# Layer-1 pooling mixer: input evacuation and group-output scaling moved to the Scalar engine, group-product PSUM banks reassigned, modulation products spread over three tiles

A Trainium2 kernel in raw Bass, reviewed for correctness before it was run.

## The reference

~~~python
import jax, jax.numpy as jnp
from jax import lax
import numpy as np
D_MODEL = 1024
BATCH = 1
SEQ = 256
DEPTH = 2
GRID_W = 64
CTX_LEN = 256
N_MIXERS = 3
MOD_CHUNKS = 6
NORM_EPS = 1e-6
SGU_CHUNK = 128
SGU_WIDTH = 2 * D_MODEL
SGU_GROUPS = 8
SGU_GROUP_DIM = SGU_WIDTH // SGU_GROUPS
POOL_WINDOWS = (2, 4, 8, 16)
POOL_WIDTH = D_MODEL
POOL_GROUPS = len(POOL_WINDOWS)
POOL_GROUP_DIM = POOL_WIDTH // POOL_GROUPS
HEAD_DIM = 128
N_Q_HEADS = D_MODEL // HEAD_DIM
N_KV_HEADS = 2
Q_PER_KV = N_Q_HEADS // N_KV_HEADS
AXIS_DIM = HEAD_DIM // 2
ROPE_THETA = 10000.0
ATTN_BLOCK = 128
PEER_HEADS = 8
PEER_KEYS = 128
PEER_EXPERTS = PEER_KEYS * PEER_KEYS
PEER_TOPK = 16
PEER_QDIM = 256
PEER_HALF = PEER_QDIM // 2
PEER_CHUNK = 128
kernel_name = 'hybrid_diffusion_sgu_pool_gqa_peer'
def _rmsnorm(x, gain):
    xf = x.astype(jnp.float32)
    y = xf * lax.rsqrt(jnp.mean(xf * xf, axis=-1, keepdims=True) + NORM_EPS)
    return (y * gain.astype(jnp.float32)).astype(x.dtype)
def _modulate(x, gain, shift, scale):
    return _rmsnorm(x, gain) * (1 + scale) + shift
def _gelu(x):
    return jax.nn.gelu(x, approximate=False)
def _sgu_mixer(h, w_in, v_gain, w_s, b_s, w_out):
    bsz, length, _ = h.shape
    z = _gelu(h @ w_in)
    u, v = z[..., :SGU_WIDTH], z[..., SGU_WIDTH:]
    v = _rmsnorm(v, v_gain).reshape(bsz, length // SGU_CHUNK, SGU_CHUNK, SGU_GROUPS, SGU_GROUP_DIM)
    sv = jnp.einsum('gpq,bnqgd->bnpgd', w_s, v) + b_s.T[:, :, None]
    return (u * sv.reshape(bsz, length, SGU_WIDTH)) @ w_out
def _pool_mixer(h, w_in, w_grp, scale, w_out):
    bsz, length, _ = h.shape
    z = (h @ w_in).astype(jnp.float32).reshape(bsz, length, POOL_GROUPS, POOL_GROUP_DIM)
    cs = jnp.concatenate([jnp.zeros_like(z[:, :1]), jnp.cumsum(z, axis=1)], axis=1)
    t = jnp.arange(length)[:, None]
    half = jnp.array(POOL_WINDOWS, dtype=jnp.int32)[None, :] // 2
    lo = jnp.clip(t - half, 0, length)
    hi = jnp.clip(t + half, 0, length)
    gidx = jnp.arange(POOL_GROUPS)[None, :]
    cnt = (hi - lo).astype(jnp.float32)[None, :, :, None]
    pooled = (cs[:, hi, gidx] - cs[:, lo, gidx]) / cnt - z
    y = jnp.einsum('blgc,gcd->blgd', pooled, w_grp.astype(jnp.float32)).reshape(bsz, length, POOL_WIDTH)
    y = (y * scale.astype(jnp.float32)).astype(h.dtype)
    return y @ w_out
def _axial_rope_tables(length):
    rows = length // GRID_W
    r, col = jnp.meshgrid(jnp.arange(rows), jnp.arange(GRID_W), indexing='ij')
    pos = jnp.stack([r.reshape(-1), col.reshape(-1)], axis=-1).astype(jnp.float32)
    freqs = ROPE_THETA ** (-jnp.arange(0, AXIS_DIM, 2, dtype=jnp.float32) / AXIS_DIM)
    ang = pos[:, :, None] * freqs
    return jnp.cos(ang), jnp.sin(ang)
def _apply_axial_rope(x, cos, sin):
    xf = x.astype(jnp.float32).reshape(*x.shape[:-1], 2, AXIS_DIM)
    x1, x2 = xf[..., :AXIS_DIM // 2], xf[..., AXIS_DIM // 2:]
    c = cos[None, :, None]
    s = sin[None, :, None]
    out = jnp.concatenate([x1 * c - x2 * s, x2 * c + x1 * s], axis=-1)
    return out.reshape(x.shape).astype(x.dtype)
def _attend(q, k, v):
    s = jnp.einsum('bqhgd,bkhd->bhgqk', q, k).astype(jnp.float32) * (HEAD_DIM ** -0.5)
    p = jax.nn.softmax(s, axis=-1).astype(v.dtype)
    return jnp.einsum('bhgqk,bkhd->bqhgd', p, v)
def _attn_mixer(h_lat, h_ctx, w_qkv, q_gain, k_gain, w_o, need_ctx):
    def project(h):
        b, l, _ = h.shape
        qkv = h @ w_qkv
        nq, nk = N_Q_HEADS * HEAD_DIM, N_KV_HEADS * HEAD_DIM
        q = _rmsnorm(qkv[..., :nq].reshape(b, l, N_Q_HEADS, HEAD_DIM), q_gain)
        k = _rmsnorm(qkv[..., nq:nq + nk].reshape(b, l, N_KV_HEADS, HEAD_DIM), k_gain)
        v = qkv[..., nq + nk:].reshape(b, l, N_KV_HEADS, HEAD_DIM)
        return q, k, v
    bsz, length, _ = h_lat.shape
    ctx_len = h_ctx.shape[1]
    q_lat, k_lat, v_lat = project(h_lat)
    q_ctx, k_ctx, v_ctx = project(h_ctx)
    cos, sin = _axial_rope_tables(length)
    q_lat = _apply_axial_rope(q_lat, cos, sin).reshape(bsz, length, N_KV_HEADS, Q_PER_KV, HEAD_DIM)
    k_lat = _apply_axial_rope(k_lat, cos, sin)
    keys = jnp.concatenate([k_lat, k_ctx], axis=1)
    vals = jnp.concatenate([v_lat, v_ctx], axis=1)
    qb = q_lat.reshape(bsz, length // ATTN_BLOCK, ATTN_BLOCK, N_KV_HEADS, Q_PER_KV, HEAD_DIM).swapaxes(0, 1)
    o = lax.map(lambda blk: _attend(blk, keys, vals), qb)
    y_lat = o.swapaxes(0, 1).reshape(bsz, length, N_Q_HEADS * HEAD_DIM) @ w_o
    y_ctx = None
    if need_ctx:
        qc = q_ctx.reshape(bsz, ctx_len, N_KV_HEADS, Q_PER_KV, HEAD_DIM)
        y_ctx = _attend(qc, k_ctx, v_ctx).reshape(bsz, ctx_len, N_Q_HEADS * HEAD_DIM) @ w_o
    return y_lat, y_ctx
def _peer(h, w_q, k1, k2, u_tab, v_tab):
    n_tok = h.shape[0]
    q = (h @ w_q).reshape(n_tok, PEER_HEADS, PEER_QDIM)
    s1 = jnp.einsum('thd,hnd->thn', q[..., :PEER_HALF], k1).astype(jnp.float32)
    s2 = jnp.einsum('thd,hnd->thn', q[..., PEER_HALF:], k2).astype(jnp.float32)
    v1, i1 = lax.top_k(s1, PEER_TOPK)
    v2, i2 = lax.top_k(s2, PEER_TOPK)
    cand = (v1[..., :, None] + v2[..., None, :]).reshape(n_tok, PEER_HEADS, PEER_TOPK * PEER_TOPK)
    cidx = (i1[..., :, None] * PEER_KEYS + i2[..., None, :]).reshape(n_tok, PEER_HEADS, PEER_TOPK * PEER_TOPK)
    best, pos = lax.top_k(cand, PEER_TOPK)
    eidx = jnp.take_along_axis(cidx, pos, axis=-1)
    gate = jax.nn.softmax(best, axis=-1).astype(h.dtype)
    def block(args):
        hc, ic, gc = args
        act = jnp.einsum('chkd,cd->chk', jnp.take(u_tab, ic, axis=0), hc)
        return jnp.einsum('chk,chkd->cd', _gelu(act) * gc, jnp.take(v_tab, ic, axis=0))
    nb = n_tok // PEER_CHUNK
    out = lax.map(block, (h.reshape(nb, PEER_CHUNK, -1),
                          eidx.reshape(nb, PEER_CHUNK, PEER_HEADS, PEER_TOPK),
                          gate.reshape(nb, PEER_CHUNK, PEER_HEADS, PEER_TOPK)))
    return out.reshape(n_tok, -1)
def setup_inputs(seed: int = 0) -> dict:
    key = jax.random.key(seed)
    ks = iter(jax.random.split(key, 32))
    def nrm(shape, scale):
        return jax.random.normal(next(ks), shape, jnp.float32) * scale
    d = D_MODEL
    n_sgu = len(range(0, DEPTH, N_MIXERS))
    n_pool = len(range(1, DEPTH, N_MIXERS))
    n_attn = len(range(2, DEPTH, N_MIXERS))
    qkv_w = (N_Q_HEADS + 2 * N_KV_HEADS) * HEAD_DIM
    return {
        'x': nrm((BATCH, SEQ, d), 1.0),
        'c': nrm((BATCH, d), 1.0),
        'ctx': nrm((BATCH, CTX_LEN, d), 1.0),
        'c_ctx': nrm((d,), 1.0),
        'ada_w': nrm((DEPTH, d, MOD_CHUNKS * d), 0.5 * d ** -0.5),
        'ada_b': nrm((DEPTH, MOD_CHUNKS * d), 0.02),
        'norm1_g': 1.0 + nrm((DEPTH, d), 0.05),
        'norm2_g': 1.0 + nrm((DEPTH, d), 0.05),
        'sgu_w_in': nrm((n_sgu, d, 2 * SGU_WIDTH), d ** -0.5),
        'sgu_v_gain': 1.0 + nrm((n_sgu, SGU_WIDTH), 0.05),
        'sgu_w_s': nrm((n_sgu, SGU_GROUPS, SGU_CHUNK, SGU_CHUNK), SGU_CHUNK ** -0.5),
        'sgu_b_s': 1.0 + nrm((n_sgu, SGU_GROUPS, SGU_CHUNK), 0.05),
        'sgu_w_out': nrm((n_sgu, SGU_WIDTH, d), SGU_WIDTH ** -0.5),
        'pool_w_in': nrm((n_pool, d, POOL_WIDTH), d ** -0.5),
        'pool_w_grp': nrm((n_pool, POOL_GROUPS, POOL_GROUP_DIM, POOL_GROUP_DIM), POOL_GROUP_DIM ** -0.5),
        'pool_scale': 1.0 + nrm((n_pool, POOL_WIDTH), 0.05),
        'pool_w_out': nrm((n_pool, POOL_WIDTH, d), POOL_WIDTH ** -0.5),
        'attn_w_qkv': nrm((n_attn, d, qkv_w), d ** -0.5),
        'attn_q_gain': 1.0 + nrm((n_attn, HEAD_DIM), 0.05),
        'attn_k_gain': 1.0 + nrm((n_attn, HEAD_DIM), 0.05),
        'attn_w_o': nrm((n_attn, N_Q_HEADS * HEAD_DIM, d), (N_Q_HEADS * HEAD_DIM) ** -0.5),
        'peer_w_q': nrm((DEPTH, d, PEER_HEADS * PEER_QDIM), d ** -0.5),
        'peer_k1': nrm((DEPTH, PEER_HEADS, PEER_KEYS, PEER_HALF), PEER_HALF ** -0.5),
        'peer_k2': nrm((DEPTH, PEER_HEADS, PEER_KEYS, PEER_HALF), PEER_HALF ** -0.5),
        'peer_u': nrm((DEPTH, PEER_EXPERTS, d), d ** -0.5),
        'peer_v': nrm((DEPTH, PEER_EXPERTS, d), PEER_HEADS ** -0.5),
        'final_gain': 1.0 + nrm((d,), 0.05),
    }
def reference(x, c, ctx, c_ctx, ada_w, ada_b, norm1_g, norm2_g, sgu_w_in, sgu_v_gain, sgu_w_s, sgu_b_s,
              sgu_w_out, pool_w_in, pool_w_grp, pool_scale, pool_w_out, attn_w_qkv, attn_q_gain, attn_k_gain,
              attn_w_o, peer_w_q, peer_k1, peer_k2, peer_u, peer_v, final_gain):
    bsz, seq, d = x.shape
    ctx_len = ctx.shape[1]
    x_lat, x_ctx = x, ctx
    for i in range(DEPTH):
        kind, j = i % N_MIXERS, i // N_MIXERS
        need_ctx = i < DEPTH - 1
        mod_lat = jnp.split((jax.nn.silu(c) @ ada_w[i] + ada_b[i])[:, None, :], MOD_CHUNKS, axis=-1)
        mod_ctx = jnp.split((jax.nn.silu(c_ctx) @ ada_w[i] + ada_b[i])[None, None, :], MOD_CHUNKS, axis=-1)
        h_lat = _modulate(x_lat, norm1_g[i], mod_lat[0], mod_lat[1])
        h_ctx = _modulate(x_ctx, norm1_g[i], mod_ctx[0], mod_ctx[1]) if (need_ctx or kind == 2) else None
        y_ctx = None
        if kind == 0:
            y_lat = _sgu_mixer(h_lat, sgu_w_in[j], sgu_v_gain[j], sgu_w_s[j], sgu_b_s[j], sgu_w_out[j])
            if need_ctx:
                y_ctx = _sgu_mixer(h_ctx, sgu_w_in[j], sgu_v_gain[j], sgu_w_s[j], sgu_b_s[j], sgu_w_out[j])
        elif kind == 1:
            y_lat = _pool_mixer(h_lat, pool_w_in[j], pool_w_grp[j], pool_scale[j], pool_w_out[j])
            if need_ctx:
                y_ctx = _pool_mixer(h_ctx, pool_w_in[j], pool_w_grp[j], pool_scale[j], pool_w_out[j])
        else:
            y_lat, y_ctx = _attn_mixer(h_lat, h_ctx, attn_w_qkv[j], attn_q_gain[j], attn_k_gain[j],
                                       attn_w_o[j], need_ctx)
        x_lat = x_lat + mod_lat[2] * y_lat
        if need_ctx:
            x_ctx = x_ctx + mod_ctx[2] * y_ctx
        f_lat_in = _modulate(x_lat, norm2_g[i], mod_lat[3], mod_lat[4]).reshape(bsz * seq, d)
        if need_ctx:
            f_ctx_in = _modulate(x_ctx, norm2_g[i], mod_ctx[3], mod_ctx[4]).reshape(bsz * ctx_len, d)
            f = _peer(jnp.concatenate([f_lat_in, f_ctx_in], axis=0), peer_w_q[i], peer_k1[i], peer_k2[i],
                      peer_u[i], peer_v[i])
            f_lat = f[:bsz * seq]
            x_ctx = x_ctx + mod_ctx[5] * f[bsz * seq:].reshape(bsz, ctx_len, d)
        else:
            f_lat = _peer(f_lat_in, peer_w_q[i], peer_k1[i], peer_k2[i], peer_u[i], peer_v[i])
        x_lat = x_lat + mod_lat[5] * f_lat.reshape(bsz, seq, d)
    return _rmsnorm(x_lat, final_gain)
_drawn_inputs = setup_inputs
def setup_inputs(seed=0):
    import zlib
    import numpy as np
    out = dict(_drawn_inputs(seed))
    spreads = {}
    factors = {'norm2_g': 2.966, 'sgu_v_gain': 4.01, 'sgu_b_s': 4.168, 'pool_scale': 4.04}
    for name, (base, spread) in spreads.items():
        noise = np.random.default_rng([zlib.crc32(name.encode()), seed]).standard_normal(out[name].shape)
        drawn = base * np.exp(spread * noise) if base else spread * noise
        out[name] = __import__('jax').numpy.asarray(drawn.astype(out[name].dtype))
    for name, factor in factors.items():
        out[name] = (out[name] * factor).astype(out[name].dtype)
    return out
~~~

## The kernel before

This version passed the check below.

Parts that the change does not touch are left out, as marked.

~~~python
from contextlib import ExitStack
import concourse.bass as bass
import numpy as np
from concourse import mybir
P = 128
D = 1024
KT = D // P
T = 256
TT = T // P
LAYERS = 2
CHUNKS = 6
EPS = 1e-6
SGU_W = 2048
SGU_FT = SGU_W // P
SGU_G = 8
HEADS = 8
KEYS = 128
TOPK = 16
HK = HEADS * TOPK
PG = 4
PAD = 8
EXP_TILES = KEYS
RAW = 4
BANKS = 4
HALF = 512
BAND = KEYS // 2
GRP = 8
NGRP = T // GRP
PAIRS = NGRP // 2
POOL_ORDER = [6, 7, 4, 5, 2, 3, 0, 1]
STREAM = [("w_v", 0, 16), ("w_u", 0, 16), ("w_out", 0, 16), ("w_q", 0, 16), ("u", 0, EXP_TILES), ("v", 0, EXP_TILES),
          ("p_in", 1, 8), ("p_out", 1, 8), ("w_q", 1, 16), ("u", 1, EXP_TILES), ("v", 1, EXP_TILES)]
BASE = {}
TOTAL = 0
# ... lines 35 to 37 left out
def build(nc, xt_d, c_d, ada_d, adab_d, n1_d, n2_d, fg_d, w_in_d, vg_d, ws_d, bs_d, w_out_d, p_in_d, p_grp_d,
          ps_d, p_out_d, w_q_d, k1_d, k2_d, u_d, v_d, out_d):
    fp32, f32r, bf16, u32 = mybir.dt.float32, mybir.dt.float32r, mybir.dt.bfloat16, mybir.dt.uint32
    ALU, ACT, AX = mybir.AluOpType, mybir.ActivationFunctionType, mybir.AxisListType
# ... lines 42 to 49 left out
    with ctx:
        def sb(name, shape, dt=fp32, at=None):
            return (at or ctx).enter_context(nc.sbuf_tensor(name, shape, dt))
        def sem(name):
            return ctx.enter_context(nc.semaphore(name))
        XT = sb("XT", [P, KT, T])
# ... lines 56 to 100 left out
        with ExitStack() as mix:
            UV = sb("UV", [P, 32, T], at=mix)
# ... lines 103 to 110 left out
            Z = sb("Z", [P, KT, PAD + T + PAD], at=mix)
# ... lines 112 to 129 left out
        with ExitStack() as tk:
            sb("under_topk", [P, 80 * T], at=tk)
            S = sb("S", [P, TT, 2 * HEADS, KEYS], at=tk)
# ... lines 133 to 136 left out
            C = sb("C", [P, HEADS, TOPK * TOPK], at=tk)
            M = sb("M", [P, HK // 2, TOPK], bf16, at=tk)
# ... lines 139 to 143 left out
        with ExitStack() as rr:
            R = sb("R", [P, EXP_TILES, T], at=rr)
# ... lines 146 to 148 left out
        ring = [ctx.enter_context(nc.psum_tensor(f"ring{b}", [P, 512], fp32)) for b in range(BANKS)]
        O = [ctx.enter_context(nc.psum_tensor(f"O{b}", [P, 512], fp32)) for b in range(4)]
# ... lines 151 to 195 left out
        s_sel = sem("s_sel")
        s_selT = sem("s_selT")
        s_eq = sem("s_eq")
        s_one = sem("s_one")
        s_grid = sem("s_grid")
        s_gated = sem("s_gated")
        s_gH2 = sem("s_gH2")
        s_gL2 = sem("s_gL2")
        s_oc_a = sem("s_oc_a")
        s_oc_v = sem("s_oc_v")
        s_ot = sem("s_ot")
        s_pooled = sem("s_pooled")
        s_pg = sem("s_pg")
        s_late = sem("s_late")
        s_vstep = sem("s_vstep")
        s_out = sem("s_out")
        block = ctx.enter_context(nc.Block())
        def pool_bank(n):
            return O[n % 4]
        def score_bank(b, tt):
            return O[2 * (b % 2) + tt]
        def modcol(layer, chunk, j=0, n=KT):
            at = (layer * CHUNKS + chunk) * KT + j
            return mod[:, at:at + n]
        first_loads = [(csT[:, :], c_d), (adab[:, :], adab_d), (n1[:, :], n1_d)]
        small_loads = [(n2[:, :], n2_d), (fg[:, :], fg_d), (vg[:, :], vg_d), (ps[:, :], ps_d), (bs[:, :, :], bs_d),
                       (ws[:, :, :], ws_d)]
        FIRST, SMALL = 16 * len(first_loads), 16 * len(small_loads)
        NORMS = 2 * LAYERS + 1
        ADA_FRONT, ADA_U0, ADA_V0, ADA_U1 = 2 * KT, 5 * KT, 6 * KT, 11 * KT
        ADA_U = (ADA_U0, ADA_U1)
        ADA_END = 12 * KT
        ADA_SLOTS = tuple(s for s in range(12) if s % 3 < 2)
        ADA_W_V = tuple(t for t in range(16) if t % 4 < 3)
        ADA_W_OUT = (4, 5, 7, 8)
        V_LO, V_HI = BAND, 124
        W_V, W_U, W_OUT = BASE["w_v", 0], BASE["w_u", 0], BASE["w_out", 0]
        ACT_EVACS = 32
        ACT_PER_LAYER = 16 + EXP_TILES
        SEARCH = 48
        HALVES = (0, BASE["p_in", 1] - BASE["u", 0])
        BY_POOL = (BASE["u", 0], BASE["u", 1] - SEARCH)
        WHOLE = (BASE["u", 0] + SEARCH, BASE["u", 1] + SEARCH - (BASE["p_in", 1] - BASE["u", 0] - SEARCH))
        @block.sync
        def _(sp):
            def load(src, base, i, s, first=False):
                if not first:
                    sp.wait_ge(s_pe, 4 * i + (base + s - 3))
                tile = src[s] if first else src[ds(4 * i + s, 1)]
                sp.dma_start(raw[s % RAW][:, :], tile).then_inc(s_raw[s % RAW], 16)
# ... lines 246 to 275 left out
            for t in range(16):
                load(stream_dram["w_out", 0], W_OUT, t // 4, t % 4)
                if t in ADA_W_OUT:
                    if t == ADA_W_OUT[0]:
                        sp.wait_ge(s_gf, SGU_FT)
                    load_ada(ada_o, m)
                    m += 1
# ... lines 283 to 314 left out
        def _(pool):
# ... lines 316 to 319 left out
            pool.iota(iota[:, :], [[1, KEYS]], base=0, channel_multiplier=0,
                      allow_small_or_imprecise_dtypes=True).then_inc(s_const, 1)
            pool.wait_ge(s_const, 5)
            pool.affine_select(out=ident[:, :], in_=ident[:, :], compare_op=ALU.not_equal, fill=1.0, base=0,
                               pattern=[[-1, P]], channel_multiplier=1).then_inc(s_const, 1)
            def low_second(layer, base, i, s):
                pool.wait_ge(s_h, 4 * i + (base + s + 1))
                nc.gpsimd.tensor_tensor(wL[s % RAW][:, HALF:], raw[s % RAW][:, HALF:], wH[s % RAW][:, HALF:].bitcast(fp32),
                                        ALU.subtract).then_inc(s_l1, 1)
            pool.wait_ge(s_acc, ADA_FRONT)
            def low_whole(base, i, s):
                pool.wait_ge(s_h, 4 * i + (base + s + 1))
                nc.gpsimd.tensor_tensor(wL[s % RAW][:, :], raw[s % RAW][:, :], wH[s % RAW][:, :].bitcast(fp32),
                                        ALU.subtract).then_inc(s_low_p, 1)
            for layer in range(LAYERS):
                base, end = (0, BASE["p_in", 1])[layer], BASE["u", layer]
# ... lines 336 to 341 left out
                if layer == 0:
                    pool.wait_ge(s_acc, ADA_U1)
                    pool.dma_start(UV[:, 0:8, :], p_grp_d).then_inc(s_late, 16)
                    pool.wait_ge(s_pe, BASE["v", 0] + 116)
                    pool.dma_start(keys[:, 0], k1_d[1]).then_inc(s_late, 16)
                    pool.dma_start(keys[:, 1], k2_d[1]).then_inc(s_late, 16)
        @block.scalar
        def _(act):
            def split_high(base, i, s):
                act.wait_ge(s_raw[s % RAW], 16 * i + (base + s) // 4 * 16 + 16)
                nc.scalar.activation(wH[s % RAW][:, :], raw[s % RAW][:, :], ACT.Copy).then_inc(s_h, 1)
            def ahead(base, i, s):
                split_high(base, i, s + 3)
            def square(j):
                return nc.scalar.activation(sq[:, j, :], XT[:, j, :], ACT.Square).then_inc(s_sq, 1)
            def root(n):
                act.wait_ge(s_ms, n + 1)
                nc.scalar.activation(std[:, :], O[0][:, 0:T], ACT.Sqrt, bias=eps[:, :]).then_inc(s_std, 1)
            def norm(n):
# ... lines 361 to 365 left out
                if n < NORMS - 1:
                    for k in range(KT):
                        act.wait_ge(s_xn, KT * n + k + 1)
                        nc.scalar.activation(hH[:, k, :], sq[:, k, :], ACT.Identity,
                                             bias=modcol(n // 2, 3 * (n % 2), k, 1)).then_inc(s_hH, 1)
            def gated_high(f, count):
                act.wait_ge(s_gf, count)
                nc.scalar.activation(gH[:, f, :], UV[:, SGU_FT + f, :], ACT.Copy).then_inc(s_gH, 1)
            def warm():
                nc.scalar.activation(tick[:, 6:7], eps[:, :], ACT.Gelu)
# ... lines 376 to 386 left out
            for layer in range(LAYERS):
                if layer == 0:
                    warm()
                    with act.Fori(0, 16 // 4) as i:
                        for s in range(4):
                            ahead(W_V, i, s)
                            act.wait_ge(s_pe, 4 * i + (W_V + s + 1))
                            nc.scalar.activation(UV[:, ds(4 * i + (SGU_FT + s), 1), :], ring[s][:, 0:T], ACT.Gelu)\
                                .then_inc(s_bank_a, 1)
                    for t in range(16):
                        ahead(W_U, t // 4, t % 4)
                        act.wait_ge(s_pe, W_U + t + 1)
                        nc.scalar.activation(UV[:, t, :], ring[t % 4][:, 0:T], ACT.Gelu).then_inc(s_bank_a, 1)
                        if t < 8:
                            c, f = t // 4, t % 4
# ... lines 402 to 408 left out
                                .then_inc(s_vstd, 1)
                        if t > 10:
                            for f in (2 * (t - 11), 2 * (t - 11) + 1):
                                gated_high(f, f + 1)
                    for f in range(10, SGU_FT):
                        gated_high(f, f + 1)
                    act.wait_ge(s_small, SMALL)
                    warm_root()
                    for j in range(KT):
                        for kk in range(2):
                            ahead(W_OUT, j // 2, 2 * (j % 2) + kk)
                        if j:
                            act.wait_ge(s_bank_v, 4 + j)
                            square(j - 1)
                    act.wait_ge(s_bank_v, 4 + KT)
                    square(KT - 1)
                else:
                    base = BASE["p_in", 1]
                    for j in range(KT):
                        ahead(base, j // 4, j % 4)
                    warm_root()
                    for f in range(KT):
                        gated_high(f, SGU_FT + f + 1)
                    base = BASE["p_out", 1]
                    for j in range(KT):
                        ahead(base, j // 4, j % 4)
                        if j:
                            act.wait_ge(s_bank_v, 4 + 16 + j)
                            square(j - 1)
                    act.wait_ge(s_bank_v, 4 + 16 + KT)
                    square(KT - 1)
                norm(2 * layer + 1)
                with act.Fori(0, 16 // 4) as i:
                    for s in range(4):
                        ahead(BASE["w_q", layer], i, s)
                        act.wait_ge(s_pe, 4 * i + (BASE["w_q", layer] + s + 1))
                        nc.scalar.activation(UV[:, ds(4 * i + s, 1), :], ring[s][:, 0:T], ACT.Copy)\
                            .then_inc(s_bank_a, 1)
                def experts(lo, hi):
                    with act.Fori(lo // 4, hi // 4) as i:
                        for s in range(4):
                            ahead(BASE["u", layer], i, s)
                            act.wait_ge(s_pe, 4 * i + (BASE["u", layer] + s + 1))
                            nc.scalar.activation(R[:, ds(4 * i + s, 1), :], ring[s][:, 0:T], ACT.Gelu)\
                                .then_inc(s_bank_a, 1)
# ... lines 454 to 459 left out
                def gelu(i, s):
                    row = R[:, ds(4 * i + (BAND + s), 1), :]
                    nc.scalar.activation(row, row, ACT.Gelu).then_inc(s_bank_a, 1)
                def wide_experts(lo, hi):
                    with act.Fori(lo // 4, hi // 4) as i:
                        for s in range(4):
# ... lines 466 to 468 left out
                            if lo or s:
                                gelu(i, s - 1)
                            act.wait_ge(s_pe, 4 * i + (BASE["u", layer] + BAND + s + 1))
                            nc.scalar.activation(R[:, ds(4 * i + (BAND + s), 1), :], ring[s][:, T:2 * T], ACT.Copy)\
                                .then_inc(s_hl, 1)
# ... lines 474 to 479 left out
                def split_gated(i, s, first=False):
                    if not first:
                        act.wait_ge(s_pe, 4 * i + (BASE["v", layer] + s - 3))
                    nc.scalar.activation(gateH[s % 4][:, :], R[:, ds(4 * i + s, 1), :].rearrange("p a t -> p (a t)"),
                                         ACT.Copy).then_inc(s_gH2, 1)
                last = BAND // 4 - 1
                for s in range(4):
# ... lines 487 to 492 left out
                    ahead(BASE["u", layer] + BAND, last, s)
                    act.wait_ge(s_pe, BASE["u", layer] + BAND + 4 * last + s + 1)
                    nc.scalar.activation(R[:, BAND + 4 * last + s, :], ring[s][:, T:2 * T], ACT.Copy).then_inc(s_hl, 1)
                act.wait_ge(s_sum, BAND * (layer + 1))
                gelu(last, 3)
# ... lines 498 to 521 left out
                for tt in range(TT):
                    nc.scalar.activation(otok[:, tt, 0:512], O[2 * tt][:, :], ACT.Copy).then_inc(s_oc_a, 1)
                act.wait_ge(s_pe, base + EXP_TILES)
                nc.scalar.activation(otok[:, 1, 512:1024], O[3][:, :], ACT.Copy).then_inc(s_oc_a, 1)
                for j in range(KT):
                    act.wait_ge(s_res, KT * layer + j + 1)
# ... lines 528 to 530 left out
        def _(dve):
# ... lines 532 to 538 left out
            def low_first(base, i, s):
                dve.wait_ge(s_h, 4 * i + (base + s + 1))
                nc.vector.tensor_tensor(wL[s % RAW][:, 0:HALF], raw[s % RAW][:, 0:HALF],
                                        wH[s % RAW][:, 0:HALF].bitcast(fp32), ALU.subtract).then_inc(s_l0, 1)
            def low_tile(base, i, s):
                dve.wait_ge(s_h, 4 * i + (base + s + 1))
                nc.vector.tensor_tensor(wL[s % RAW][:, :], raw[s % RAW][:, :], wH[s % RAW][:, :].bitcast(fp32),
                                        ALU.subtract).then_inc(s_low, 1)
            def ahead(base, i, s):
                low_first(base, i, s + 2)
            def ahead_whole(base, i, s):
                low_tile(base, i, s + 2)
            def add_ada(sums, x, tile, m, k):
                a, w = sums[:, x, :], csT[:, k:k + 1]
                if k == 0:
                    nc.vector.tensor_scalar(a, tile[:, :], w, None, ALU.mult).then_inc(s_acc, 1)
                else:
                    dve.wait_ge(s_acc, m)
                    nc.vector.scalar_tensor_tensor(a, tile[:, :], w, a, ALU.mult, ALU.add).then_inc(s_acc, 1)
            def ada_front(m):
                dve.wait_ge(s_front[m], 16)
                add_ada(acc_f, m // KT, ada_f[m], m, m % KT)
            def ada_tile(place, sums, x, m):
                dve.wait_ge(s_ada[m % 4], 16 * ((m - ADA_FRONT) // 4 + 1))
                add_ada(sums, x, place[m % len(place)], m, m % KT)
# ... lines 564 to 585 left out
            def scaled(n, k):
                nc.vector.scalar_tensor_tensor(sq[:, k, :], XT[:, k, :], gs[:, n, k:k + 1], rstd[:, :], ALU.mult,
                                               ALU.mult).then_inc(s_xn, 1)
            def low_h(n, k):
                dve.wait_ge(s_hH, KT * n + k + 1)
                nc.vector.scalar_tensor_tensor(hL[:, k, :], sq[:, k, :], modcol(n // 2, 3 * (n % 2), k, 1),
                                               hH[:, k, :].bitcast(fp32), ALU.add, ALU.subtract).then_inc(s_hin, 1)
            def norm(n):
                inverse_root(n)
# ... lines 595 to 605 left out
                for k in range(KT):
                    low_h(n, k)
                    if k + 2 < KT:
                        scaled(n, k + 2)
            def residual(layer, chunk, j, bank, half=0):
                return nc.vector.scalar_tensor_tensor(XT[:, j, :], bank[:, half * T:half * T + T],
                                                      modcol(layer, chunk, j, 1), XT[:, j, :], ALU.mult, ALU.add)
# ... lines 613 to 617 left out
            def window_ready(g):
# ... lines 619 to 627 left out
                step(nc.vector.reciprocal(window(3 + g), hi_t))
            nc.vector.memset(tick[:, 1:2], 0.0).then_inc(s_bank_v, 4)
            nc.vector.memset(tick[:, 2:3], 0.0).then_inc(s_bank_a, 4)
            dve.wait_ge(s_first, FIRST)
# ... lines 632 to 648 left out
            for layer in range(LAYERS):
                if layer == 0:
# ... lines 651 to 656 left out
                    def gate_tile(f):
                        dve.wait_ge(s_mixed, f + 1)
                        g = f // (SGU_FT // SGU_G)
                        nc.vector.scalar_tensor_tensor(
                            hf[:, f % 8, :].rearrange("p (c t) -> p c t", c=TT),
                            O[f % 4][:, 0:T].rearrange("p (c t) -> p c t", c=TT), vg[:, f:f + 1],
                            bs[:, g:g + 1, :].to_broadcast([P, TT, P]), ALU.mult, ALU.add).then_inc(s_sv, 1)
                    def gate_by(f):
                        dve.wait_ge(s_sv, f + 1)
                        dve.wait_ge(s_bank_a, 4 + SGU_FT + f + 1)
                        nc.vector.tensor_tensor(UV[:, SGU_FT + f, :], hf[:, f % 8, :], UV[:, f, :], ALU.mult)\
                            .then_inc(s_gf, 1)
                    def gated_low(f):
                        dve.wait_ge(s_gH, f + 1)
                        nc.vector.tensor_tensor(gL[:, f, :], UV[:, SGU_FT + f, :], gH[:, f, :].bitcast(fp32),
                                                ALU.subtract).then_inc(s_gL, 1)
                    for t in range(16):
                        ahead(W_U, t // 4, t % 4)
# ... lines 675 to 699 left out
                    for f in range(12, SGU_FT):
                        gate_tile(f)
                        gate_by(f)
                        gated_low(f - 4)
                    for f in range(12, SGU_FT):
                        gated_low(f)
                    for j in range(KT):
                        for s in range(2):
                            ahead(W_OUT, j // 2, 2 * (j % 2) + s)
                            if 2 * j + s - 1 in ADA_W_OUT:
                                ada_tile(ada_o, acc_s, 2, m)
                                m += 1
                        dve.wait_ge(s_pe, W_OUT + 4 * (j // 2) + 3 + j % 2)
                        residual(0, 2, j, ring[j % 4]).then_inc(s_bank_v, 1)
                else:
                    base = BASE["p_in", 1]
                    W = PAD + T + PAD
                    step(nc.vector.memset(Z[:, :, 0:PAD], 0.0))
                    step(nc.vector.memset(Z[:, :, PAD + T:], 0.0))
                    lev = [hf[:, :, :].rearrange("p a b -> p (a b)")[:, a * 2 * W:(a + 1) * 2 * W]
                           .rearrange("p (c w) -> p c w", c=2) for a in range(2)]
                    def pooled_full(n):
                        dve.wait_ge(s_pg, n + 1)
                        nc.vector.tensor_scalar(UV[:, SGU_FT + n, :], pool_bank(n)[:, 0:T],
                                                ps[:, POOL_ORDER[n]:POOL_ORDER[n] + 1], None, ALU.mult).then_inc(s_gf, 1)
                    def pooled_low(n):
                        dve.wait_ge(s_gH, SGU_FT + n + 1)
                        nc.vector.tensor_tensor(gL[:, n, :], UV[:, SGU_FT + n, :], gH[:, n, :].bitcast(fp32),
                                                ALU.subtract).then_inc(s_gL, 1)
                    for j in range(KT):
                        ahead(base, j // 4, j % 4)
                        f = POOL_ORDER[j]
                        g = f // 2
                        dve.wait_ge(s_pe, base + j + 1)
                        nc.vector.tensor_copy(Z[:, f, PAD:PAD + T], ring[j % 4][:, 0:T]).then_inc(s_bank_v, 1)
                        if j == 4:
                            modulations(7, (8, 9, 10), O[3], (3,))
                        if j % 2 == 0:
                            continue
                        dve.wait_ge(s_bank_v, 4 + KT + j + 1)
                        z2 = Z[:, 2 * g:2 * g + 2, :]
                        after(step(nc.vector.tensor_tensor(lev[0][:, :, 1:W - 1], z2[:, :, 0:W - 2], z2[:, :, 1:W - 1],
                                                           ALU.add)))
                        lo, hi, cur = 1, W - 1, 0
                        for m in range(1, g + 1):
                            r = 1 << (m - 1)
                            lo, hi = lo + r, hi - r
                            after(step(nc.vector.tensor_tensor(lev[1 - cur][:, :, lo:hi], lev[cur][:, :, lo - r:hi - r],
                                                               lev[cur][:, :, lo + r:hi + r], ALU.add)))
                            cur = 1 - cur
                        pooled = vtok[:, 0, 2 * g * T:(2 * g + 2) * T].rearrange("p (c t) -> p c t", c=2)
                        after(steps[0])
                        after(step(nc.vector.tensor_tensor(pooled, lev[cur][:, :, PAD:PAD + T],
                                                           window(3 + g)[:, None, :].to_broadcast([P, 2, T]), ALU.mult)))
                        nc.vector.tensor_tensor(pooled, pooled, z2[:, :, PAD:PAD + T], ALU.subtract).then_inc(s_pooled, 1)
                        if j > 4:
                            pooled_full(j - 5)
                            pooled_full(j - 4)
                        if j > 6:
                            pooled_low(0)
                            pooled_low(1)
                    for n in range(4, KT):
                        pooled_full(n)
                        pooled_low(n - 2)
                    pooled_low(KT - 2)
                    pooled_low(KT - 1)
                    base = BASE["p_out", 1]
                    for j in range(KT):
                        ahead(base, j // 4, j % 4)
                        dve.wait_ge(s_pe, base + j + 1)
                        residual(1, 2, j, ring[j % 4]).then_inc(s_bank_v, 1)
                norm(2 * layer + 1)
                def top16(values, out_v, out_i):
                    after(step(nc.vector.max(out_v[:, 0:8], values)))
                    a = step(nc.vector.max_index(out_i[:, 0:8], out_v[:, 0:8], values))
                    after(a)
                    after(step(nc.vector.match_replace(values, out_v[:, 0:8], values, -3.0e38)))
                    after(step(nc.vector.max(out_v[:, 8:16], values)))
                    return step(nc.vector.max_index(out_i[:, 8:16], out_v[:, 8:16], values))
                def fetch_scores(b):
                    for tt in range(TT):
                        dve.wait_ge(s_sc, 8 * layer + 2 * b + tt + 1)
                        nc.vector.tensor_copy(S[:, tt, 4 * b:4 * b + 4, :],
                                              score_bank(b, tt)[:, :].rearrange("p (a n) -> p a n", a=4))\
# ... lines 784 to 795 left out
                def topk_step(n):
# ... lines 797 to 810 left out
                    elif n == 39:
# ... lines 812 to 816 left out
                        nc.vector.tensor_tensor(ex[:, :, :, :].rearrange("p t h k -> p (t h) k"), b,
                                                b[:, :, 0:1].to_broadcast([P, TT * HEADS, TOPK]),
                                                ALU.subtract).then_inc(s_diff, 1)
                        after(steps[0])
                    elif n == 40:
# ... lines 822 to 864 left out
                def times_gates(i, x, band):
                    dve.wait_ge(s_eq, 2 * i + ((2 * layer + band) * NGRP + x + 1))
                    gates = selG[:, ds(2 * GRP * i + GRP * x, GRP), :, :]
                    nc.vector.tensor_tensor(
                        oneA[x][:, :, :, :].rearrange("p t g (n two) -> p t g n two", two=2),
                        oneE[:, :, None, :].to_broadcast([P, GRP, 3, BAND]).rearrange("p t g (n two) -> p t g n two", two=2),
                        gates[:, :, :, None, :].to_broadcast([P, GRP, 3, BAND // 2, 2]), ALU.mult).then_inc(s_one, 1)
                def multiply(i, x, band):
                    dve.wait_ge(s_grid, 2 * i + ((2 * layer + band) * NGRP + x + 1))
                    r = R[:, band * BAND:(band + 1) * BAND, ds(2 * GRP * i + GRP * x, GRP)]
                    nc.vector.tensor_tensor(r, (O, ring)[band][x][:, :].rearrange("p (t n) -> p n t", t=GRP), r,
                                            ALU.mult).then_inc(s_gated, 1)
                def gate_step(i, s, band, first=False, last=False):
                    if s == 0:
# ... lines 879 to 914 left out
                def low_gated(i, s):
                    dve.wait_ge(s_gH2, 4 * i + (layer * EXP_TILES + s + 1))
                    gated = ds(4 * i + s, 1)
                    nc.vector.tensor_tensor(gateL[s % 4][:, :],
                                            R[:, gated, :].rearrange("p a t -> p (a t)"),
                                            gateH[s % 4][:, :].bitcast(fp32), ALU.subtract).then_inc(s_gL2, 1)
                def whole_sum(i, s):
                    dve.wait_ge(s_hl, 4 * i + (layer * BAND + s + 1))
                    row = R[:, ds(4 * i + (BAND + s), 1), :].rearrange("p a t -> p (a t)")
                    nc.vector.tensor_tensor(row, ring[s % 4][:, 0:T], row, ALU.add).then_inc(s_sum, 1)
                for s in range(4):
                    ahead_whole(base + BAND, 0, s)
# ... lines 927 to 995 left out
                if layer == 0:
                    modulations(6, (6, 7), ring[3], (2,))
                dve.wait_ge(s_pe, base + EXP_TILES)
                nc.vector.tensor_copy(otok[:, 0, 512:1024], O[1][:, :]).then_inc(s_oc_v, 1)
                for j in range(KT):
                    if j % 2 == 0:
                        dve.wait_ge(s_ot, layer * 4 + j // 2 + 1)
                    residual(layer, 5, j, ring[j // 2], j % 2).then_inc(s_res, 1)
                norm(2 * layer + 2)
        @block.tensor
        def _(pe):
            mm = nc.tensor.matmul
            def tile_product(base, i, s, bank, xH, xL, k0=0, first=True, last=True, pairs=None, whole=None, by_pool=None):
                if whole is not None:
                    pe.wait_ge(s_low, 4 * i + (base - WHOLE[whole] + s + 1))
                if by_pool is not None:
                    pe.wait_ge(s_low_p, 4 * i + (base - BY_POOL[by_pool] + s + 1))
                for k in range(KT):
# ... lines 1014 to 1020 left out
                    ins = mm(bank[:, 0:T], b, xH[:, k0 + k, :], start=False, stop=(last and k == KT - 1))
                ins.then_inc(s_pe, 1)
            def first_two(base, n, emptied, before):
                for t in range(2):
                    pe.wait_ge(emptied, before + t + 1)
                for k in range(KT):
# ... lines 1027 to 1029 left out
                    for t in range(2):
                        a, b = wH[t][:, k * P:k * P + P], wL[t][:, k * P:k * P + P]
                        mm(ring[t][:, 0:T], a, hH[:, k, :], start=(k == 0), stop=False)
                        mm(ring[t][:, 0:T], a, hL[:, k, :], start=False, stop=False)
                        ins = mm(ring[t][:, 0:T], b, hH[:, k, :], start=False, stop=(k == KT - 1))
                        if k == KT - 1:
                            ins.then_inc(s_pe, 1)
            def stage(name, layer, emptied, before, lo=0, hi=None, **made):
                base = BASE[name, layer]
                tiles = {n: t for n, l, t in STREAM}[name]
                with pe.Fori(lo // 4, (tiles if hi is None else hi) // 4) as i:
                    for s in range(4):
                        pe.wait_ge(emptied, 4 * i + (before + s + 1))
                        tile_product(base, i, s, ring[s], hH, hL, **made)
            def mean(n, j):
                pe.wait_ge(s_sq, KT * n + j + 1)
                ins = mm(O[0][:, 0:T], mean_w[:, :], sq[:, j, :], start=(j == 0), stop=(j == KT - 1))
                if j == KT - 1:
                    ins.then_inc(s_ms, 1)
            def modulations(sums, lo, hi, summed, bank):
                pe.wait_ge(s_acc, summed)
                for x in range(lo, hi):
                    for j in range(KT):
                        at = KT * (x - lo) + j
                        ins = mm(bank[:, at:at + 1], sums[:, x, j * P:j * P + P], ones[:, :], start=True, stop=True)
                ins.then_inc(s_modp, 1)
            def mix_tile(f):
                if f == 0:
                    pe.wait_ge(s_vn, TT)
                if f >= 4:
                    pe.wait_ge(s_sv, f - 3)
                for c in range(TT):
                    ins = mm(O[f % 4][:, c * P:c * P + P], vtok[:, c, f * P:f * P + P],
                             ws[:, f // (SGU_FT // SGU_G), :], start=True, stop=True)
                ins.then_inc(s_mixed, 1)
            def group_product(n):
                f = POOL_ORDER[n]
                pe.wait_ge(s_pooled, n // 2 + 1)
                if n == 3:
                    pe.wait_ge(s_mod, 7)
                if n >= 4:
                    pe.wait_ge(s_gf, SGU_FT + n - 3)
                wg = UV[:, 0:8, :].rearrange("p a b -> p (a b)")
                for kk in range(2):
                    at, k = (2 * f + kk) * P, f // 2 * 2 + kk
                    ins = mm(pool_bank(n)[:, 0:T], wg[:, at:at + P], vtok[:, 0, k * T:k * T + T],
                             start=(kk == 0), stop=(kk == 1))
                ins.then_inc(s_pg, 1)
            def scores(layer, j):
                pe.wait_ge(s_bank_a, 4 + ACT_EVACS + ACT_PER_LAYER * layer + j + 1)
                b = j // 4
                if b > 1 and j % 4 == 0:
                    pe.wait_ge(s_scc, 8 * layer + 2 * (b - 1))
                for tt in range(TT):
                    ins = mm(score_bank(b, tt)[:, j % 4 * P:j % 4 * P + P], UV[:, j, tt * P:tt * P + P],
                             keys[:, j % 2, j // 2, :], start=True, stop=True)
                    if j % 4 == 3:
                        ins.then_inc(s_sc, 1)
            pe.wait_ge(s_const, 6)
            modulations(acc_f, 0, 1, KT, O[3])
# ... lines 1090 to 1092 left out
            for layer in range(LAYERS):
                if layer == 0:
# ... lines 1095 to 1122 left out
                    for f in range(12, SGU_FT):
                        mix_tile(f)
                    for t in range(2 * KT):
                        i, s = t // 4, t % 4
                        j, kk = 2 * i + s % 2, s // 2
                        if kk == 0:
                            pe.wait_ge(s_bank_v, j + 1)
                        tile_product(W_OUT, i, s, ring[j % 4], gH, gL, KT * kk, first=(kk == 0), last=(kk == 1),
                                     pairs=(s_gL, KT * kk, 2) if t in (0, 2) else None)
                        if kk and i:
                            mean(1, j - 2)
                    pe.wait_ge(s_sv, SGU_FT)
                    modulations(acc_s, 2, 3, ADA_U0, O[3])
                else:
                    first_two(BASE["p_in", 1], 2, s_bank_v, KT)
                    for j in range(2, KT):
                        pe.wait_ge(s_bank_v, KT + j + 1)
                        tile_product(BASE["p_in", 1], j // 4, j % 4, ring[j % 4], hH, hL)
                        if j == 3:
                            modulations(acc_v, 2, 5, ADA_U1, O[3])
                        if j == 4:
                            pe.wait_ge(s_late, 48)
                        if j > 3 and j % 2 == 0:
                            group_product(j - 4)
                            group_product(j - 3)
                    for n in range(4, KT):
                        group_product(n)
                    for j in range(KT):
                        pe.wait_ge(s_bank_v, 2 * KT + j + 1)
                        tile_product(BASE["p_out", 1], j // 4, j % 4, ring[j % 4], gH, gL,
                                     pairs=(s_gL, SGU_FT, 2) if j == 0 else None)
                        if j > 1:
                            mean(3, j - 2)
                if layer == 0:
                    pe.wait_ge(s_keys, 32)
                n = 2 * layer + 1
                mean(n, KT - 2)
                mean(n, KT - 1)
# ... lines 1161 to 1184 left out
                def grid_step(i, s, band, first=False, last=False):
# ... lines 1186 to 1189 left out
                    if s == 2 and last:
                        grids(i, 1, band)
                def wide_product(base, i, s, bank):
                    pe.wait_ge(s_low, 4 * i + (base - WHOLE[layer] + s + 1))
                    for k in range(KT):
                        mm(bank[:, :], wH[s][:, k * P:k * P + P], hX[:, k, :, :].rearrange("p two t -> p (two t)"),
                           start=(k == 0), stop=False)
                        ins = mm(bank[:, 0:T], wL[s][:, k * P:k * P + P], hH[:, k, :], start=False, stop=(k == KT - 1))
                    ins.then_inc(s_pe, 1)
                def banded(i, first=False, last=False):
                    for s in range(4):
# ... lines 1201 to 1214 left out
                def values(i, s, first=False, last=False):
                    pe.wait_ge(s_gL2, 4 * i + (layer * EXP_TILES + s + 1))
                    pe.wait_ge(s_low, 4 * i + (base - WHOLE[layer] + s + 1))
                    for half in range(2):
# ... lines 1219 to 1227 left out
                        if last and half == 0:
                            ins.then_inc(s_half, 1)
                    ins.then_inc(s_pe, 1)
                for s in range(4):
                    values(0, s, first=(s == 0))
# ... lines 1233 to 1270 left out
def kernel(**inputs):
# ... lines 1272 to 1304 left out
    args = [nc.dram_tensor(f"in_{k}", v.shape, mybir.dt.from_np(v.dtype), kind="ExternalInput").ap()
            for k, v in arrays.items()]
    out = nc.dram_tensor("out_t", (P, KT, T), mybir.dt.float32, kind="ExternalOutput").ap()
# ... lines 1308 to 1311 left out
~~~

## The change

The change takes work off the Vector engine in the layer-1 pooling mixer. The Scalar engine now copies each input-projection tile from PSUM into `Z`, and it forms the rounded high half of the scaled group output directly from PSUM. The Vector engine computes the low half from the same bank, so the intermediate in `UV` disappears. Two group products use free `ring` banks so that fewer of them wait for an `O` bank, and the three modulation products are issued one per tile instead of in a single burst.

~~~diff
--- before.py
+++ after.py
@@ -210,9 +210,9 @@
         s_vstep = sem("s_vstep")
         s_out = sem("s_out")
         block = ctx.enter_context(nc.Block())
         def pool_bank(n):
-            return O[n % 4]
+            return (O[0], O[1], O[2], O[3], ring[2], ring[3], O[0], O[1])[n]
         def score_bank(b, tt):
             return O[2 * (b % 2) + tt]
         def modcol(layer, chunk, j=0, n=KT):
             at = (layer * CHUNKS + chunk) * KT + j
@@ -423,13 +423,24 @@
                     act.wait_ge(s_bank_v, 4 + KT)
                     square(KT - 1)
                 else:
                     base = BASE["p_in", 1]
+                    def pooled_high(n):
+                        act.wait_ge(s_pg, n + 1)
+                        f = POOL_ORDER[n]
+                        nc.scalar.activation(gH[:, n, :], pool_bank(n)[:, 0:T], ACT.Copy, scale=ps[:, f:f + 1])\
+                            .then_inc(s_gH, 1)
                     for j in range(KT):
                         ahead(base, j // 4, j % 4)
+                        act.wait_ge(s_pe, base + j + 1)
+                        nc.scalar.activation(Z[:, POOL_ORDER[j], PAD:PAD + T], ring[j % 4][:, 0:T], ACT.Copy)\
+                            .then_inc(s_bank_v, 1)
+                        if j in (5, 7):
+                            pooled_high(j - 5)
+                            pooled_high(j - 4)
+                    for n in range(4, KT):
+                        pooled_high(n)
                     warm_root()
-                    for f in range(KT):
-                        gated_high(f, SGU_FT + f + 1)
                     base = BASE["p_out", 1]
                     for j in range(KT):
                         ahead(base, j // 4, j % 4)
                         if j:
@@ -714,25 +725,20 @@
                 else:
                     base = BASE["p_in", 1]
                     W = PAD + T + PAD
                     step(nc.vector.memset(Z[:, :, 0:PAD], 0.0))
-                    step(nc.vector.memset(Z[:, :, PAD + T:], 0.0))
+                    after(step(nc.vector.memset(Z[:, :, PAD + T:], 0.0)))
                     lev = [hf[:, :, :].rearrange("p a b -> p (a b)")[:, a * 2 * W:(a + 1) * 2 * W]
                            .rearrange("p (c w) -> p c w", c=2) for a in range(2)]
-                    def pooled_full(n):
-                        dve.wait_ge(s_pg, n + 1)
-                        nc.vector.tensor_scalar(UV[:, SGU_FT + n, :], pool_bank(n)[:, 0:T],
-                                                ps[:, POOL_ORDER[n]:POOL_ORDER[n] + 1], None, ALU.mult).then_inc(s_gf, 1)
                     def pooled_low(n):
                         dve.wait_ge(s_gH, SGU_FT + n + 1)
-                        nc.vector.tensor_tensor(gL[:, n, :], UV[:, SGU_FT + n, :], gH[:, n, :].bitcast(fp32),
-                                                ALU.subtract).then_inc(s_gL, 1)
+                        f = POOL_ORDER[n]
+                        nc.vector.scalar_tensor_tensor(gL[:, n, :], pool_bank(n)[:, 0:T], ps[:, f:f + 1],
+                                                       gH[:, n, :].bitcast(fp32), ALU.mult, ALU.subtract).then_inc(s_gL, 1)
                     for j in range(KT):
                         ahead(base, j // 4, j % 4)
                         f = POOL_ORDER[j]
                         g = f // 2
-                        dve.wait_ge(s_pe, base + j + 1)
-                        nc.vector.tensor_copy(Z[:, f, PAD:PAD + T], ring[j % 4][:, 0:T]).then_inc(s_bank_v, 1)
                         if j == 4:
                             modulations(7, (8, 9, 10), O[3], (3,))
                         if j % 2 == 0:
                             continue
@@ -752,18 +758,12 @@
                         after(step(nc.vector.tensor_tensor(pooled, lev[cur][:, :, PAD:PAD + T],
                                                            window(3 + g)[:, None, :].to_broadcast([P, 2, T]), ALU.mult)))
                         nc.vector.tensor_tensor(pooled, pooled, z2[:, :, PAD:PAD + T], ALU.subtract).then_inc(s_pooled, 1)
                         if j > 4:
-                            pooled_full(j - 5)
-                            pooled_full(j - 4)
-                        if j > 6:
-                            pooled_low(0)
-                            pooled_low(1)
+                            pooled_low(j - 5)
+                            pooled_low(j - 4)
                     for n in range(4, KT):
-                        pooled_full(n)
-                        pooled_low(n - 2)
-                    pooled_low(KT - 2)
-                    pooled_low(KT - 1)
+                        pooled_low(n)
                     base = BASE["p_out", 1]
                     for j in range(KT):
                         ahead(base, j // 4, j % 4)
                         dve.wait_ge(s_pe, base + j + 1)
@@ -1045,15 +1045,16 @@
                 pe.wait_ge(s_sq, KT * n + j + 1)
                 ins = mm(O[0][:, 0:T], mean_w[:, :], sq[:, j, :], start=(j == 0), stop=(j == KT - 1))
                 if j == KT - 1:
                     ins.then_inc(s_ms, 1)
-            def modulations(sums, lo, hi, summed, bank):
+            def modulations(sums, lo, hi, summed, bank, signal=True):
                 pe.wait_ge(s_acc, summed)
                 for x in range(lo, hi):
                     for j in range(KT):
                         at = KT * (x - lo) + j
                         ins = mm(bank[:, at:at + 1], sums[:, x, j * P:j * P + P], ones[:, :], start=True, stop=True)
-                ins.then_inc(s_modp, 1)
+                if signal:
+                    ins.then_inc(s_modp, 1)
             def mix_tile(f):
                 if f == 0:
                     pe.wait_ge(s_vn, TT)
                 if f >= 4:
@@ -1066,10 +1067,12 @@
                 f = POOL_ORDER[n]
                 pe.wait_ge(s_pooled, n // 2 + 1)
                 if n == 3:
                     pe.wait_ge(s_mod, 7)
-                if n >= 4:
-                    pe.wait_ge(s_gf, SGU_FT + n - 3)
+                if n in (4, 5):
+                    pe.wait_ge(s_bank_v, 4 + KT + n + 3)
+                if n > 5:
+                    pe.wait_ge(s_gL, SGU_FT + n - 5)
                 wg = UV[:, 0:8, :].rearrange("p a b -> p (a b)")
                 for kk in range(2):
                     at, k = (2 * f + kk) * P, f // 2 * 2 + kk
                     ins = mm(pool_bank(n)[:, 0:T], wg[:, at:at + P], vtok[:, 0, k * T:k * T + T],
@@ -1137,10 +1140,11 @@
                     first_two(BASE["p_in", 1], 2, s_bank_v, KT)
                     for j in range(2, KT):
                         pe.wait_ge(s_bank_v, KT + j + 1)
                         tile_product(BASE["p_in", 1], j // 4, j % 4, ring[j % 4], hH, hL)
-                        if j == 3:
-                            modulations(acc_v, 2, 5, ADA_U1, O[3])
+                        if j < 5:
+                            x = j - 2
+                            modulations(acc_v, j, j + 1, ADA_U1, O[3][:, KT * x:], signal=(j == 4))
                         if j == 4:
                             pe.wait_ge(s_late, 48)
                         if j > 3 and j % 2 == 0:
                             group_product(j - 4)
~~~

## The check

The check is the build for the chip, then a run in the instruction-level simulator with its race detector on. The run must end, and the outputs must be finite and agree with the reference within bounds. The ways it can end:

A. it passes
B. a data race: two accesses to the same memory (SBUF, PSUM or DRAM) that nothing orders, a PSUM bank conflict among them
C. a semaphore race: a wait that different increments can meet, or an increment or clear that is not ordered with a wait and can change what the wait sees
D. deadlock or hang: instructions wait on each other for ever, whether the build finds the cycle, the simulator stops, or the run times out
E. NaN or inf turns up in an output or on the way
F. wrong values: finite, but they differ from the reference by more than the check allows
G. a read of memory that was never written or still holds another tile's data, or an access out of bounds
H. the build refuses the kernel: no space, an operand or instruction that the hardware rules do not allow, or a check of the builder such as low-precision accumulation
I. the chip stops the program with an error

## The review, before the run

**`s_bank_v`, now incremented by two engines.** The count is 4 from the initial memset, 8 from the layer-0 residuals (12), 8 from the Scalar copies into `Z` (20), and 8 from the `p_out` residuals (28).
- Scalar passed `act.wait_ge(s_bank_v, 4 + KT)` before its first increment, so 12 comes first.
- Vector passes `dve.wait_ge(s_bank_v, 4 + KT + j + 1)` with j=7, which is 20, before any `p_out` residual.
- The increments therefore form one order, and no wait can be met by the wrong one.

**Group-product banks.** Groups 0 to 3 use O[0..3], 4 and 5 use ring[2] and ring[3], and 6 and 7 use O[0] and O[1].
- Group 4 waits for 4+8+7 = 19, which is tile 6 leaving ring[2]. Group 5 waits for 20, tile 7 leaving ring[3].
- Group 6 waits for `s_gL` 17, `pooled_low(0)`, and group 7 waits for 18. Each low step waited on `s_gH`, so both readers of the bank are done.
- `p_out` tile 2 reuses ring[2], but its own wait (19) covers only the tile-6 copy. The cover comes from `pairs=(s_gL, SGU_FT, 2)` on `p_out` tile 0, which should reach `s_gL` 24 before PE moves on. Those lines are hidden, but the old kernel needed the same full wait for `gL`.
- `mean(3, 0)` into O[0] comes after that point too.
- Scalar and Vector read a given bank in sequence through `s_gH`, so there is no bank collision.

**O[3] and modulation.** The calls with j=2,3,4 read `sums[:, j]` into columns 0–7, 8–15 and 16–23, the old layout. Each matmul starts and stops alone. Only j=4 signals, so the `s_modp` count is unchanged. Vector reads O[3] after that signal, and group 3 still waits for `s_mod` 7.

**Deadlock.**
- Scalar trip j splits tile j+3 and then waits for PE tile j. Vector trip j makes the low half of tile j+2 before any wait on tile j.
- At j=5, `pooled_high(0)` and `(1)` need `s_pg` 2. PE issues those products before tile 5, and besides `s_late` 48 they need only `s_pooled` 1 from Vector trip 1.
- Vector trip 4 waits for modulation after PE tile 4, whose low half came in trip 2.
- Tile 7 follows groups 2 and 3, which need `s_pooled` 2 and `s_mod` 7, from Vector trips 3 and 4.
- Groups 6 and 7 need Vector trip 7's pooled result, which needs only the tile-7 copy. No cycle is found.

**`Z`.**
- Scalar writes columns PAD to PAD+T, and Vector memsets only the pads. Scalar's first two copies are not ordered against the memsets, but the bytes are disjoint.
- The added `after(step(...))` covers both memsets before Vector reads the pads, replacing the separation that the removed copies gave.
- Earlier users of the overlaid memory are ordered through the layer-0 PE work and the norm, which `s_pe` carries to Scalar.

**`gH` and `gL` written earlier.** `gL` used to be written only after tile 7; now it starts at trip 5, while PE may still read `hH` and `hL`. Layer 0 already writes `gH` during `w_u`, and the allocations appear separate. The `acc_v` reads finish before PE tile 5, which gates the first new write.

**Operands and numerics.**
- `ps` is visible to Scalar through its earlier `s_small` wait.
- The Trainium skill's ScalarE page allows a per-partition pointer scale, and `Copy` carries no pointer bias here.
- `pooled_low` computes in0·ps − gH with one PSUM tensor input, as `residual` already does. Both engines form the fp32 product, so high plus low reconstructs it as before.
- Slicing the sliced `O[3]` AP follows existing use on `lev` and `z2`.

**`s_gf`** no longer rises past 16 in layer 1. Every visible wait above 16 is removed; a hidden one would hang.

The place of least trust is the early reuse of ring[2] and ring[3], covered by the hidden `pairs` waits. Next come the unordered but disjoint `Z` pad memsets.

Chances: A 0.81, B 0.07, C 0.02, D 0.04, E 0.01, F 0.02, G 0.01, H 0.02, I 0.00.

Forecast: A.

## The result

The version passed the check. It also gave the right result on a Trainium2 chip.

## An earlier try

An earlier version of this change failed with a data race:

~~~text
RaceCondition: Single-core race (core 0)
READ(Z) without proper synchronization with prior op WRITE(Z) which is DVE instruction #1256, but this READ is only synchronized with DVE instructions through #1255.
Prior Instruction I-5553 : DVE Memset out=[dt.float32@Z_set:[[2176, 128], [272, 8], [1, 8]]] mode=Const constant=0  update:S[s_vstep]++1
Current Instruction I-5560 : DVE TensorTensor wait:S[s_bank_v]>=14 out=[dt.float32@hf_set+1:[[2048, 128], [272, 2], [1, 270]]] in=[dt.float32@Z_set+1632:[[2176, 128], [272, 2], [1, 270]], dt.float32@Z_set+1633:[[2176, 128], [272, 2], [1, 270]]] op=AluOpType.add  update:S[s_vstep]++1
~~~

From that version to this one:

~~~diff
--- before.py
+++ after.py
@@ -720,19 +720,19 @@
                             if 2 * j + s - 1 in ADA_W_OUT:
                                 ada_tile(ada_o, acc_s, 2, m)
                                 m += 1
                         dve.wait_ge(s_pe, W_OUT + 4 * (j // 2) + 3 + j % 2)
                         residual(0, 2, j, ring[j % 4]).then_inc(s_bank_v, 1)
                 else:
                     base = BASE["p_in", 1]
                     W = PAD + T + PAD
                     step(nc.vector.memset(Z[:, :, 0:PAD], 0.0))
-                    step(nc.vector.memset(Z[:, :, PAD + T:], 0.0))
+                    after(step(nc.vector.memset(Z[:, :, PAD + T:], 0.0)))
                     lev = [hf[:, :, :].rearrange("p a b -> p (a b)")[:, a * 2 * W:(a + 1) * 2 * W]
                            .rearrange("p (c w) -> p c w", c=2) for a in range(2)]
                     def pooled_low(n):
                         dve.wait_ge(s_gH, SGU_FT + n + 1)
                         f = POOL_ORDER[n]
                         nc.vector.scalar_tensor_tensor(gL[:, n, :], pool_bank(n)[:, 0:T], ps[:, f:f + 1],
                                                        gH[:, n, :].bitcast(fp32), ALU.mult, ALU.subtract).then_inc(s_gL, 1)
                     for j in range(KT):
                         ahead(base, j // 4, j % 4)
~~~

## Which parts matter

Each of these was run through the same check:

- the change without its part at lines 427 to 728 (from `for j in range(KT):`) of the kernel before: deadlocked ("DeadlockException: Deadlock detected! / simulate(): machine quiescent with 22 timeline(s) still parked — deadlock: /   core 0 I-10594: parked on SemWait { wait: SyncWait { sync_type: semaphore, id: 143, ant_name: Some("s_bank_v"), wait_mode: sem_ge_imm, wait_value: Some(13), wait_reg: None }, receive_overhead_ns: 12 }")
- the change without its part at lines 733 to 734 (from `dve.wait_ge(s_pe, base + j + 1)`) of the kernel before: failed with a data race ("PsumBankConflict: PSUM bank conflict (core 0): Activation READ(ring0) and the earlier DVE READ(ring0) both use PSUM bank 0, partitions 0-31, and nothing orders them: the earlier instruction is DVE instruction #1259 and engine Activation is only synchronized with DVE instructions through #1255. Two engines may not access one 2048-byte PSUM bank within the same 32-partition quadrant at the same time, reads included and whether or not their bytes overlap (here partitions 0-127 on DVE and 0-127 on Activation): the bank is one single-ported RAM per partition ")
- the change without its part at lines 1070 to 1142 (from `if n >= 4:`) of the kernel before: deadlocked ("DeadlockException: Deadlock detected! / simulate(): machine quiescent with 38 timeline(s) still parked — deadlock: /   core 0 I-10741: parked on DeviceAcquire { device: Engine { engine: PE, component: WAIT_STAGE }, role: OTHER, parts: DeviceParts { mask: 65535, mode: 0 } }")

## Why

The version passed in the simulator and gave the right result on a chip. The earlier try and the three part-left-out runs show which places were close to failing.

**Pad memsets of `Z`.** The earlier try differed by one wrapper and raced. Its reader waited on `S[s_bank_v]>=14`, which is `4 + KT + j + 1` at j=1. The write it had not waited for was the Vector memset of `Z` at offset 0, the left pad.

In the kernel before, Vector itself incremented `s_bank_v` with `nc.vector.tensor_copy(Z[:, f, PAD:PAD + T], ...)`, issued after the memsets. Waiting for 14 therefore also covered those memsets. Once Scalar does the increments, the same wait proves that Scalar's copies have landed and says nothing about Vector's two memsets.

The line `after(step(nc.vector.memset(Z[:, :, PAD + T:], 0.0)))` restores that order. It also covers the left pad, because both memsets step `s_vstep` and the wait follows the second. Program order on Vector was not accepted as a substitute.

**Copies moved to Scalar.** Without the part at lines 427 to 728, which holds the Scalar change and also the memset wait and the new `pooled_low`, a wait for `s_bank_v` 13 never ended. Setup gives 4 and the layer-0 residuals 8, so 13 needs the first copy into `Z`. Among the printed waits, `pe.wait_ge(s_bank_v, KT + j + 1)` equals 13 at j=4, where PE wants `ring[0]` back. Vector's copies are gone in that run and Scalar's were never added, so no instruction that could run supplies the increment.

Without the removal at lines 733 to 734, both engines read `ring0` with nothing between them, and the run stopped on a PSUM bank conflict although both accesses are reads. This is also why `pooled_high` and `pooled_low`, which read one bank, need `dve.wait_ge(s_gH, SGU_FT + n + 1)`. The same wait also orders the read of `gH`. Dropping it should bring that conflict or another race, on `gH` or with the PE write of the bank (not run).

**Group banks.** The old wait was `pe.wait_ge(s_gf, SGU_FT + n - 3)`, which is 17 at n=4. The `pooled_full` calls that raised `s_gf` past 16 are gone. With lines 1070 to 1142 left out, which also puts back the single modulation call, PE reaches group 4 after tile 7 and no later or earlier instruction supplies 17. That run deadlocked. Its message names only the PE wait stage, so the link to `s_gf` is inferred from the code.

The new waits count out as follows:
- Group 4 waits for 4+8+4+3 = 19, the seventh copy, which empties `ring[2]`. Group 5 waits for 20, which empties `ring[3]`.
- Groups 6 and 7 wait for `s_gL` 17 and 18, raised by `pooled_low(0)` and `pooled_low(1)`, the last readers of `O[0]` and `O[1]`.
- A count one lower for group 4 would let PE write a bank still being read (not run). Groups 6 and 7 also wait for `s_pooled` 4, which Vector signals after `pooled_low(0)` and `pooled_low(1)`, so the `s_gL` wait is not their only cover.

**Modulation products.** The three calls fill columns 0, 8 and 16 onward of `O[3]`, as the single call did. Only j=4 signals, so `s_modp` rises once as before.

**Numbers.** High and low halves use the same bank and the same `ps[:, f:f + 1]`, so low is the scaled value minus the stored high half.

**Not settled.** The reuse of `ring[2]` by `p_out` tile 2 has a wait of 19, which does not cover `pooled_low(4)`. A cover comes from the `s_gL` pairs wait on tile 0, whose body is not printed; the pass agrees with it. The `signal` argument and the spread modulation calls were not run without their parts on their own.

## On a chip

This version gave the right result in the chip run reported. In general a simulator pass leaves open whether two engines' fp32 products and the rounding into `gH` match the chip bit for bit, and for that nothing is shown. For the earlier try's race, not run on a chip, the Trainium skill's VectorE page reports that a Vector op can read stale bytes from the Vector op just before it when no semaphore stands between, and that in the cases measured one intervening op removed this, which is not a guarantee of order.

## The review in hindsight

The forecast was right. The deciding step was the line under `Z`: "The added `after(step(...))` covers both memsets before Vector reads the pads, replacing the separation that the removed copies gave." That is exactly what the earlier try lacked.

The counts of 19 and 20 for groups 4 and 5, 17 and 18 for groups 6 and 7, and the remark that a leftover `s_gf` wait above 16 would hang also agree with the runs.

One step is thin. The review names "the unordered but disjoint `Z` pad memsets" as the second least trusted place, meaning Scalar's writes against the memsets. The pair that raced in the earlier try, and that this version orders, was Vector's own read of the pads after its own memset. The review covered that pair in one clause and did not spell out why the copies had ordered it: the awaited semaphore used to be incremented by Vector, and `s_bank_v` changed its producer while the wait line stayed the same.

## What to carry to other kernels

When an instruction moves to another engine, list every wait on the semaphore it increments and ask which other reads and writes that wait was silently covering for the old producer. A wait that keeps its count can lose an ordering, as the `Z` memsets did. Check also that every old wait still has an incrementer, that the old copy is really gone, and that two engines reading one PSUM bank within the same 32-partition quadrant have a semaphore between them, since reads against reads conflict too.
